# A change to a kernel

A Trainium2 kernel in raw Bass. Each change is traced through the code before it is run; then its result is given, and at the end why.

## The inputs

From the reference program:

~~~python
D_MODEL = 1024
BATCH = 1
SEQ = 256
DEPTH = 2
ATT_HEADS = 8
ATT_HEAD_DIM = 64
ATT_WIDTH = ATT_HEADS * ATT_HEAD_DIM
MOBA_BLOCK = 256
MOBA_TOPK = 3
MOBA_Q_CHUNK = 32
RET_HEADS = 4
RET_HEAD_DIM = 128
RET_WIDTH = RET_HEADS * RET_HEAD_DIM
RET_CHUNK = 128
ROPE_BASE = 10000.0
IN_PROJ_WIDTH = 3 * ATT_WIDTH + 4 * RET_WIDTH
D_FF = 2816
N_EXPERTS = 8
TOP_K = 2
EXPERT_D_FF = 2816
MOE_GROUP = 128
EPS = 1e-6
HEAD_DIM = 64
BLOCK_Q = 128
ROPE_THETA = 10000.0
GRID_W = 64
N_EVEN = (DEPTH + 1) // 2
N_ODD = DEPTH // 2
GMLP_GROUPS = 8
GMLP_GROUP_DIM = 64
GMLP_CHUNK = 128
GMLP_WIDTH = GMLP_GROUPS * GMLP_GROUP_DIM
DIFF_HEADS = 4
DIFF_D = 64
DIFF_V = 2 * DIFF_D
MLA_HEADS = 8
MLA_Q_RANK = 256
MLA_KV_RANK = 128
MLA_NOPE = 64
MLA_ROPE = 32
MLA_V = 64
GQA_Q_HEADS = 8
GQA_KV_HEADS = 2
GQA_GROUP = GQA_Q_HEADS // GQA_KV_HEADS
GQA_DIM = 64
EVEN_IN = 2 * GMLP_WIDTH + 2 * DIFF_HEADS * 2 * DIFF_D + DIFF_HEADS * DIFF_V
EVEN_OUT = GMLP_WIDTH + DIFF_HEADS * DIFF_V
def setup_inputs(seed=0):
    out = dict(first_inputs(seed))
    for name, value in second_inputs(seed + 1).items():
        if name != "x":
            out[name + "_2"] = value
    return out
def setup_inputs(seed=0):
    import zlib
    import numpy as np
    out = dict(_drawn_inputs(seed))
    spreads = {}
    factors = {'ret_out_g': 3.069,
     'ffn1_norm_2': 5.212,
     'ffn2_norm_2': 6.627,
     'ev_norm_2': 3.275,
     'ev_sgu_norm_2': 8.0,
     'ev_b_s_2': 7.55,
     'ev_q_norm_2': 8.0,
     'ev_k_norm_2': 8.0,
     'ev_lam_q1_2': 57.346,
     'ev_lam_k1_2': 56.753,
     'ev_lam_q2_2': 8.0,
     'ev_lam_k2_2': 5.119,
     'ev_sub_norm_2': 23.388,
     'od_norm_2': 8.0,
     'od_cq_norm_2': 8.0,
     'od_ckv_norm_2': 8.0,
     'od_mla_q_norm_2': 8.0,
     'od_mla_k_norm_2': 8.0,
     'od_gqa_q_norm_2': 8.0,
     'od_gqa_k_norm_2': 8.0}
    for name, (base, spread) in spreads.items():
        noise = np.random.default_rng([zlib.crc32(name.encode()), seed]).standard_normal(out[name].shape)
        drawn = base * np.exp(spread * noise) if base else spread * noise
        out[name] = __import__('jax').numpy.asarray(drawn.astype(out[name].dtype))
    for name, factor in factors.items():
        out[name] = (out[name] * factor).astype(out[name].dtype)
    return out
~~~

## The kernel

This version passes the check below. Parts that the changes do not touch are left out, as marked.

~~~python
import numpy as np
import concourse.bass as bass
import concourse.mybir as mybir
from concourse.alu_op_type import AluOpType as ALU
F32 = mybir.dt.float32
F32R = mybir.dt.float32r
BF16 = mybir.dt.bfloat16
U32 = mybir.dt.uint32
ACTF = mybir.ActivationFunctionType
AX = mybir.AxisListType
ds = bass.ds
P = 128
S = 256
NT = S // P
D = 1024
KD = D // P
FF = 2816
STEP_F = 256
STEPS = FF // STEP_F
NE = 8
SLAB = 512
RAW, SPL = 12, 6
UNITS_GU, UNITS_D = 4, 2
FFN_UNITS = STEPS * (UNITS_GU + UNITS_D)
# ... lines 25 to 37 left out
TABLES = {"ident": P, "causal": P, "decay": 4 * S, "ret_cos": NT * 64, "ret_sin": NT * 64,
# ... lines 39 to 47 left out
class Engine:
    def __init__(self, nc, queue, name):
        self.q, self.sem, self.count, self.seen = queue, nc.alloc_semaphore(name), 0, {}
    def need(self, *marks):
        for sem, value in marks:
            if self.seen.get(sem.name, 0) < value:
                self.q.wait_ge(sem, value)
                self.seen[sem.name] = value
    def did(self, ins):
        ins.then_inc(self.sem, 1)
        self.count += 1
        return (self.sem, self.count)
    def run(self, marks, op, *args, **kw):
        self.need(*marks)
        return self.did(op(*args, **kw))
def program(nc, io, out):
    sp, act, pe, dve = nc.sync, nc.scalar, nc.tensor, nc.vector
    SP, ACT, PE, DVE, POOL = (Engine(nc, q, n) for q, n in ((sp, "sp_count"), (act, "act_count"), (pe, "pe_count"),
                                                            (dve, "dve_count"), (nc.gpsimd, "pool_count")))
    compute = (mybir.EngineType.Activation, mybir.EngineType.PE, mybir.EngineType.DVE)
    def sb(name, shape, dt=F32):
        return nc.alloc_sbuf_tensor(name, shape, dt)
    def over(name, shape, base, skip=0, dt=F32):
        return nc.alloc_sbuf_tensor_at(name, shape, dt, offset=base + skip)
    def sem(name):
        return nc.alloc_semaphore(name)
    raw = [sb(f"raw{i}", [P, 1024]) for i in range(RAW)]
    hi = [sb(f"hi{i}", [P, 1024], F32R) for i in range(SPL)]
    lo = [sb(f"lo{i}", [P, 1024], F32R) for i in range(SPL)]
    x = sb("x_res", [P, NT, D])
    gates = sb("gates", [P, 2, D])
# ... lines 79 to 85 stand in the diff
    at_proj = at
    at = nc.sbuf_base
    qkT = sb("qkT", [P, 16, S])
    at_qkT = at
    at = nc.sbuf_base
    probs = sb("probs", [P, 2, NT * S])
    at_probs = at
    probsT = sb("probsT", [P, 2, NT * S])
    tables = sb("tables_sb", [P, sum(TABLES.values())])
    cols = sb("cols_sb", [P, P])
    rows = sb("rows", [P, sum(n for _, n in ROWS)])
    at_rows = nc.sbuf_base - 4 * sum(n for _, n in ROWS)
    acc_sum = [over(f"acc_sum{i}", [P, SLAB], at_rows + 2048 * i) for i in range(2)]
    small = sb("small", [P, 256])
    c_cols = sb("c_cols", [P, KD])
# ... lines 101 to 106 left out
    r_keep = sb("r_keep", [P, NT])
    whole_ss = sb("whole_ss", [P, 2 * NT * 8])
    eps_col = sb("eps_col", [P, 1])
    mask_pair = [sb("ident_bf16", [P, P], BF16), sb("causal_bf16", [P, P], BF16)]
    mod_rows = over("mod_rows", [P, 6 * D], at_proj)
    silu_g = over("silu_g", [P, NT, STEP_F], at_qkT, 8192)
    hid = over("hid", [P, NT, STEP_F], at_qkT, 10240)
    hidT = [over("hidT_hi", [P, 2 * S], at_qkT, 12288, F32R), over("hidT_lo", [P, 2 * S], at_qkT, 14336, F32R)]
    ada_slot = [over(f"ada_slot{i}", [P, 2, SLAB], at_qkT, 4096 * i) for i in range(2)]
    ada_sum = acc_sum
    vec_rows = over("vec_rows", [P, P], at_xn, 4096)
    bias_pieces = sb("bias_pieces", [32, P])
    rope_tmp = over("rope_tmp", [P, 2048], at_qkT, 8192)
    k_full = over("k_full", [P, NT, 768], at_gates)
    probs_d = over("probs_d", [P, 4, NT * S], at_gates)
    gqa_tmp = over("gqa_tmp", [P, 2048], at_gates)
# ... lines 123 to 128 stand in the diff
    top_idx = sb("top_idx", [P, NT, 8], U32)
    router = sb("router_sb", [P, KD, NE])
    router_g = sb("router_g", [P, KD, NE])
    router_b = sb("router_b", [P, NE])
    xn_split = [over("xn_hi", [P, NT, D], at_proj, 8192, F32R), over("xn_lo", [P, NT, D], at_proj, 16384, F32R)]
    onehot = over("onehot", [P, NT, 2, P], at_proj, 24576, F32R)
    onehotT = over("onehotT", [P, 2 * NT * P], at_proj, 26624, F32R)
    x_pair = over("x_pair", [P, KD, 2 * P], at_probs)
    ysum = over("ysum", [P, NT, D], at_qkT)
    y_split = [[over(f"y{z}_{part}", [P, D], (at_proj, at_xn)[z], 4096 * i, F32R) for i, part in enumerate(("hi", "lo"))]
               for z in range(2)]
    ones_sq = sb("ones_sq", [P, P])
    picked = sb("picked", [P, 2 * NE])
    slot_of = sb("slot_of", [P, 2 * NE])
# ... lines 143 to 145 left out
    hT_full = over("hT_full", [P, KD, S], at_probs)
    w_s = over("w_s", [P, 8, P], at_proj, 4 * 2560)
    w_sT = over("w_sT", [P, 8, P], at_proj, 4 * (3584 + 2560))
    weights_T = over("weights_T", [P, 4, NT * S], at_probs)
    final_g = over("final_g", [P, D], at_probs)
    xg = over("xg", [P, NT, D], at_proj)
    final_rows = sb("final_rows", [KD, P])
    final_cols = sb("final_cols", [P, KD])
    moe_y = sem("moe_y")
    psum = [nc.alloc_psum_tensor(f"bank{i}", [P, 512], F32) for i in range(8)]
# ... lines 156 to 172 left out
    def row(name):
        return rows[:, row_at[name]:row_at[name] + dict(ROWS)[name]]
    ident = table("ident")
# ... lines 176 to 182 left out
    raw_full = [sem(f"raw_full{i}") for i in range(RAW)]
    hi_done, lo_done, unit_free = sem("hi_done"), sem("lo_done"), sem("unit_free")
    stage_units = [36, FFN_UNITS, 36, NE * FFN_UNITS, 0, FFN_UNITS, 28, FFN_UNITS, FFN_UNITS, 23, FFN_UNITS]
    total = sum(stage_units)
    st = {"load": 0, "split": 0, "use": 0, "lap": 0, "sp_lap": 0, "acc": 0, "acc_load": 0}
    split_raw = [r for r, kind in enumerate(RAW_KINDS) if kind == "s"]
# ... lines 189 to 197 left out
    def split_end(u):
        return raw_of(u) + 1
    def load(*parts):
        u, lap = st["load"], st["sp_lap"]
        st["load"] += 1
        slot = u % RAW
        if u >= RAW:
            sp.wait_ge(lo_done, u - RAW + 1 + 12 * lap)
            if whole_raw(u - RAW):
                sp.wait_ge(unit_free, whole_unit_of(u - RAW) + 1)
# ... lines 208 to 220 left out
    def acc_one():
# ... lines 222 to 234 left out
        dve.wait_ge(raw_full[r % RAW], 32 * (r // RAW + 1))
        for kk in range(2):
# ... lines 237 to 241 left out
            else:
                DVE.need(acc_mark[0])
                ins = dve.scalar_tensor_tensor(out=acc[:, :], in0=src, scalar=c, in1=acc[:, :], op0=ALU.mult, op1=ALU.add)
                if kk and (i >= 3 or j == 0):
                    ins.then_inc(lo_done, 4 if 0 < i < 4 and j == 0 else 1)
# ... lines 247 to 252 left out
        elif j == 3:
            acc_waiting.append((i, m))
# ... lines 255 to 264 left out
        part = (mod_cols if i < 3 else bias_cols)[:, c0:c0 + 4]
        m = DVE.run([cond_columns[i], *bias_mark], dve.tensor_tensor, mod_cols[:, c0:c0 + 4], psum[2][:, 4 * i:4 * i + 4], part, ALU.add)
        bank_mark[2] = (m,)
        return m
    def direct_unit(i, r):
        pe.wait_ge(raw_full[r % RAW], 32 * (r // RAW + 1))
# ... lines 271 to 290 left out
    def split_high():
        u, lap = st["split"], st["lap"]
# ... lines 293 to 298 left out
        act.wait_ge(raw_full[r % RAW], 32 * (r // RAW + 1) + 32 * lap)
        before = u - 2 * SPL if u - SPL in whole_units else u - SPL
        if before >= 0:
            act.wait_ge(unit_free, before + 1 + 12 * lap)
        src, high, low = parts_of(u)
        act.activation(high, src, ACTF.Copy).then_inc(hi_done, passed[0] + 1)
    def split_low():
        u, lap = st["split"] - 1, st["lap"]
# ... lines 307 to 311 left out
        dve.tensor_tensor(low, src, high.bitcast(F32), ALU.subtract).then_inc(lo_done, n)
# ... lines 313 to 317 left out
    def split_to(n):
        while st["split"] < min(n, total):
            split_one()
    def unit(u, k=2, width=512):
        return [s[u % SPL][:, 0:k * width].rearrange("p (k n) -> p k n", k=k) for s in (hi, lo)]
    def whole(u, k=2, width=512):
        r = raw_of(u)
        pe.wait_ge(raw_full[r % RAW], 32 * (r // RAW + 1))
# ... lines 326 to 336 left out
    bank_mark = [()] * 8
    def slab(width, evacuate, turned=None, kd=KD, left=aT):
# ... lines 339 to 341 left out
        for t in range(NT):
            PE.need(*bank_mark[t])
            for j in range(n_units):
                if t == 0:
                    pe.wait_ge(lo_done, split_end(u + j))
# ... lines 347 to 355 left out
                if t == NT - 1:
                    ins.then_inc(unit_free, 1)
            if t == 0:
                mark0 = PE.did(ins)
# ... lines 360 to 362 left out
        bank_mark[1] = evacuate(1, psum[1][:, 0:width], (unit_free, u + n_units))
    FRONT_ORDER = [(t, j) for t in range(NT) for j in range(4)]
    def front_slab(evacuate, turned, banks, order=FRONT_ORDER, behind=lambda t, j: None):
        u = st["use"]
        split_to(u + 4)
        seen = []
        for t, j in order:
# ... lines 370 to 377 left out
            if t == 1:
                ins.then_inc(unit_free, 1)
            elif j == 3:
                mark0 = PE.did(ins)
# ... lines 382 to 385 left out
        bank_mark[banks[1]] = evacuate(1, psum[banks[1]][:, :], (unit_free, u + 4))
    def slab_by_unit(width, evacuate, banks, hook, left=aT, kd=KD, marks=(), ahead=lambda j: None, splits=4):
# ... lines 388 to 391 left out
        for j in range(n_units):
            pe.wait_ge(lo_done, split_end(u + j))
            w = unit(u + j)
            for t in range(NT):
# ... lines 396 to 401 left out
                if t == 0 and j == n_units - 1:
                    mark0 = PE.did(ins)
            ins.then_inc(unit_free, 1)
            st["use"] += 1
            if j == n_units - 1:
                for t, mark in enumerate((mark0, (unit_free, u + n_units))):
                    bank_mark[banks[t]] = evacuate(t, psum[banks[t]][:, 0:width], mark)
# ... lines 409 to 413 left out
        for part in parts:
# ... lines 415 to 418 left out
    def out_unit(u, i, t, left, first, last):
        half, kp = i // 2, i % 2
        w = unit(u + i)
        for kk in range(2):
            k = 2 * kp + kk
            ins = passes(psum[4 + 2 * t + half][:, :], [a[:, k, t * P:(t + 1) * P] for a in left],
                         [r[:, kk, :] for r in w], first and k == 0, last and k == 3)
        return ins
    def out_first(left, marks, hook):
        u = st["use"]
        split_to(u + 4)
        PE.need(*marks)
        for i in range(4):
            pe.wait_ge(lo_done, split_end(u + i))
# ... lines 433 to 435 left out
            out_unit(u, i, 1, left, True, False).then_inc(unit_free, 1)
            st["use"] += 1
            split_ahead()
            hook(i)
        return (unit_free, u + 4)
    def out_second(left, marks, between=lambda: None, gate=None, inside=lambda i: None, ahead=3):
        u = st["use"]
        split_to(u + 4)
        for i in range(4):
            PE.need(*marks[0:2 * (i + 1)])
            pe.wait_ge(lo_done, split_end(u + i))
# ... lines 447 to 451 left out
        for half in range(2):
            bank_mark[4 + half] = gated_add(0, half, psum[4 + half][:, :], (mark00, mark01)[half], gate)
        for i in range(4):
            out_unit(u, i, 1, left, False, True).then_inc(unit_free, 1)
            inside(i)
        st["use"] += 4
        split_to(u + 4 + ahead)
        def add_second(half):
            bank_mark[6 + half] = gated_add(1, half, psum[6 + half][:, :], (unit_free, u + 2 * half + 2), gate)
        late.append(lambda: add_second(0))
        late.append(lambda: add_second(1))
    def turn_behind(turned):
        return lambda t, j: turn_second(turned) if (t, j) == (0, 1) else None
    def turn_second(turned):
        if turned and turned.get("second"):
            turned["marks"][1] = turned.pop("second")()
    class Events:
        def __init__(self, name):
# ... lines 470 to 476 stand in the diff
        front = turned and turned.get("full")
        for j in range(UNITS_GU):
            if t == 0 and not front:
                pe.wait_ge(lo_done, split_end(u + j) + 12 * lap)
            w = whole(u + j) if front else unit(u + j)
            for kk in range(2):
                k = 2 * j + kk
                if front:
                    PE.need(front[t][k])
                    ins = pe.matmul(psum[t][:, :], hT_full[:, k, t * P:(t + 1) * P], w[:, kk, :], start=k == 0, stop=k == KD - 1)
                    continue
                if turned:
                    PE.need(turned["marks"][t][k])
                ins = passes(psum[t][:, :], [a[:, k, t * P:(t + 1) * P] for a in aT],
                             [r[:, kk, :] for r in w], k == 0, k == KD - 1)
            if t == 1:
                ins.then_inc(unit_free, 1)
            elif j == UNITS_GU - 1:
                ins.then_inc(ffn["ev"].gu, 1)
            if t == 0 and turned and j == turned.get("at", 1):
                turn_second(turned)
    def silu_mul(t, u_end, g, lap, weight, scale=None):
        if t == 0:
            act.wait_ge(ffn["ev"].gu, g + 1 + 2 * lap)
        else:
            act.wait_ge(unit_free, u_end + 12 * lap)
        if g > 0:
            act.wait_ge(ffn["ev"].hid, 2 * (g - 1) + t + 1 + 4 * lap)
        act.activation(silu_g[:, t, :], psum[t][:, 0:STEP_F], ACTF.Silu,
                       scale=scale(t) if scale else 1.0).then_inc(ffn["ev"].silu, 1)
        dve.wait_ge(ffn["ev"].silu, 2 * g + t + 1 + 4 * lap)
        if g > 0:
            dve.wait_ge(ffn["ev"].turned, g + 2 * lap)
        up = psum[t][:, STEP_F:2 * STEP_F]
        weight = weight or scale
        if weight is None:
            ins = dve.tensor_tensor(hid[:, t, :], silu_g[:, t, :], up, ALU.mult)
        else:
# ... lines 515 to 540 stand in the diff
            for t in range(NT):
                for half in range(2):
                    ins = passes(psum[4 + 2 * t + half][:, :],
# ... lines 544 to 551 stand in the diff
            for half in range(2):
                ins = passes(psum[4 + 2 * t + half][:, :],
                             [a[:, f * S + t * P:f * S + (t + 1) * P] for a in hidT],
                             [r[:, half * SLAB:(half + 1) * SLAB] for r in w], False, last and f == 1)
            if t == 1:
                ins.then_inc(unit_free, 1)
        return ins
    def last_turn(g, t):
        bank = psum[(2, 0)[t]]
        pe.wait_ge(ffn["ev"].hid, 2 * g + t + 1)
        for f in range(2):
            ins = pe.transpose(bank[:, f * P:(f + 1) * P], hid[:, t, f * P:(f + 1) * P], ident)
        src = bank[:, 0:S].rearrange("p (f s) -> p f s", f=2)
        dst = [v[:, :].rearrange("p (f s) -> p f s", f=2)[:, :, t * P:(t + 1) * P] for v in hidT]
        if t == 0:
            h = ACT.run([PE.did(ins)], act.activation, dst[0], src, ACTF.Copy)
            return DVE.run([h], dve.tensor_tensor, dst[1], src, dst[0].bitcast(F32), ALU.subtract)
        ins.then_inc(ffn["ev"].turned, 1)
        act.wait_ge(ffn["ev"].turned, g + 1)
        act.activation(dst[0], src, ACTF.Copy).then_inc(ffn["ev"].hi, 1)
        dve.wait_ge(ffn["ev"].hi, g + 1)
        dve.tensor_tensor(dst[1], src, dst[0].bitcast(F32), ALU.subtract).then_inc(ffn["ev"].lo, 1)
        return (ffn["ev"].lo, g + 1)
    def pe_downs_last(u, g, end):
        pe.wait_ge(ffn["ev"].lo, g)
        pe_down_tile(u, 0, False)
        ready = [last_turn(g, 0)]
        pe_down_tile(u, 1, False)
        ready.append(last_turn(g, 1))
        PE.need(ready[0])
        mark0 = PE.did(pe_down_tile(u + UNITS_D, 0, True))
        end()
        PE.need(ready[1])
        pe_down_tile(u + UNITS_D, 1, True)
        return [mark0, (unit_free, u + 2 * UNITS_D)]
    def ffn_load(gate, up, down):
        def gu(c):
            for k in range(UNITS_GU):
# ... lines 590 to 595 left out
        base, lap = st["load"], st["sp_lap"]
        with sp.Fori(0, (STEPS - 1) // 2) as i:
# ... lines 598 to 601 left out
        st["load"], st["sp_lap"] = base + 12 * ((STEPS - 1) // 2), lap
        dn(STEPS - 1)
    def look_ahead(n):
        for _ in range(n):
            if st["split"] < total:
                split_one()
# ... lines 608 to 615 left out
    def ffn_steps(turned=None, weight=None, scale=None, final=False, aside=None, dense=False, behind=lambda: None, awake=0):
        begin, end = aside or (lambda *n: None, lambda *n: None)
        g0, u0, lap = ffn["g"], st["use"], st["lap"]
        rounds = (STEPS - 1) // 2
        head = 1
        looped = rounds - 1 - head
        def step(g, u, lap, n, i, last=False):
            pe_gate_up(0, u, g, lap)
            silu_mul(1, u, g - 1, lap, weight, scale)
            look_ahead(UNITS_D)
            pe_turn(g - 1, lap)
            hidT_split(u, g - 1, lap)
            end(n - 1, i)
            begin(n, i, 0)
            pe_gate_up(1, u, g, lap)
            silu_mul(0, None, g, lap, weight, scale)
            look_ahead(UNITS_GU)
            if not last:
                pe_down(u + UNITS_GU, g - 1, lap, n == 1)
                begin(n, i, 1)
        def round_of(g, u, lap, i, n=1, last=False):
            for b in range(2):
                step(g + b, u + b * (UNITS_GU + UNITS_D), lap, n + b, 2 * i, last and b == 1)
        pe_gate_up(0, u0, g0, lap, turned)
# ... lines 640 to 642 left out
        silu_mul(0, None, g0, lap, weight, scale)
        pe_gate_up(1, u0, g0, lap, turned)
        stay_awake(awake, 2)
        split_to(u0 + UNITS_GU + UNITS_GU)
        run_late()
        behind()
        if turned.get("full"):
            PE.need(*turned["marks"][0], *turned["marks"][1])
        g, u = g0 + 1, u0 + UNITS_GU
        round_of(g, u, lap, 0)
        g, u = g + 2, u + RAW
        split = st["split"]
        with nc.Fori(0, looped, engines=compute) as i:
            st["lap"] = lap + i
            round_of(g, u, lap + i, i, 1 + 2 * head)
        st["lap"], st["split"] = lap, split + RAW * looped
        g, u = g + 2 * looped, u + RAW * looped
        round_of(g, u, lap, 0, STEPS - 2, True)
        g, u = g + 2, u + RAW - UNITS_D
        silu_mul(1, u, g - 1, lap, weight, scale)
        def at_end():
            look_ahead(UNITS_D)
# ... lines 665 to 670 stand in the diff
        x_mark[t] = mark
        for half in halves:
            half_mark[t, half] = mark
    mod_marks = []
    mod_rest = []
    def fetch(name, marks, *copies, Q=ACT):
        landed = sem(name)
        Q.need(*marks)
        for dst, src in copies:
            Q.q.dma_start(dst, src).then_inc(landed, 16)
        return (landed, 16 * len(copies))
    def flat(name):
        v = io[name]
        return v.rearrange({1: "a -> a", 2: "a b -> (a b)", 3: "a b c -> (a b c)"}[len(v.shape)])
    c_at = n_cols
    vectors_in = fetch("vectors_in", (), (vec_rows[0:c_at + KD, :], io["vectors"]), (ident, io["tables"][:, 0:P]), Q=SP)
    tables_in = (sem("tables_in"), 16)
    row_smalls = [(rows[:, row_at[n]:row_at[n] + k], flat(n).rearrange("(a n) -> a n", a=1).to_broadcast([P, k]))
                  for n, k in ROWS]
    rows_in = (sem("rows_in"), 16 * len(row_smalls))
    z = DVE.did(dve.memset(zeros[:, :], 0.0))
    DVE.did(dve.memset(ones_sq[:, :], 1.0))
# ... lines 693 to 696 left out
    m = PE.did(pe.transpose(psum[3][:, 0:c_at + KD], vec_rows[0:c_at + KD, :], ident[0:c_at + KD, 0:c_at + KD]))
    c_mark = ACT.run([m], act.activation, c_cols[:, :], psum[3][:, c_at:c_at + KD], ACTF.Silu)
    m = DVE.run([c_mark], dve.tensor_copy, cols[:, 0:n_cols], psum[3][:, 0:n_cols])
    bank_mark[3] = (m,)
# ... lines 701 to 704 left out
    def load_tables():
        nc.gpsimd.wait_ge(lo_done, COND_ACCS - 4)
        nc.gpsimd.dma_start(tables[:, P:], io["tables"][:, P:]).then_inc(tables_in[0], 16)
    def mask_parts():
        PE.need(tables_in)
        mask_in[:] = [DVE.run([tables_in], dve.tensor_copy, dst[:, :], src) for dst, src in zip(mask_pair, (ident, table("causal")))]
# ... lines 711 to 713 left out
    def run_late(n=9):
        while late and n:
            late.pop(0)()
            n -= 1
    def rstd_of(ss, n, width, marks):
        v, r = tiny(width), tiny(width)
        a = DVE.run(marks, dve.tensor_scalar, v, ss, 1.0 / n, EPS, ALU.mult, ALU.add)
# ... lines 721 to 724 left out
    def turn_tile(src, marks, banks):
        done, n = [], KD // len(banks)
        for i, b in enumerate(banks):
            PE.need(*marks, *bank_mark[b])
            for kk in range(n):
                ins = pe.transpose(psum[b][:, kk * P:(kk + 1) * P], src(n * i + kk), ident)
            done.append((b, range(n * i, n * (i + 1)), PE.did(ins)))
# ... lines 732 to 747 left out
        for kk in (k, k + 1):
            a = op([m, *marks], hT_full[:, kk, t * P:(t + 1) * P], psum[b][:, (kk - ks.start) * P:(kk - ks.start + 1) * P],
                   gain(kk), bias(kk))
        bank_mark[b] = (a,)
# ... lines 752 to 755 left out
        return ACT.run(marks, act.activation, out, bank, ACTF.Identity, scale=gain, bias=bias)
# ... lines 757 to 759 left out
        part = pair_of(t, k)
        return ACT.run([mark], act.activation, part[1], part[0], ACTF.Copy)
    def lo_pair(t, k, mark):
        part = pair_of(t, k)
# ... lines 764 to 780 left out
    def rstd_tile(t):
        ss, v = tiny(2), tiny(2)
        for half in range(2):
            part = slice(half * SLAB, (half + 1) * SLAB)
# ... lines 785 to 794 left out
    def normed_modulated(gain, bias, marks=(), awake=(0, 0)):
        def second():
            run_late()
            stay_awake(awake[1], 1)
# ... lines 799 to 802 left out
        split_to(st["use"] + 2)
        turned = scaled_turn(0)
        stay_awake(awake[0], 1)
        front = {"full": [modulated_first(turned, gain, bias, marks), None], "marks": [None, None], "second": second}
        return front
    def normed_plain(gain):
# ... lines 809 to 812 left out
        marks = [tile(0)[0], None]
        run_late()
        split_to(st["use"] + 4)
        def second():
            run_late()
            done, sq = tile(1)
            a = ACT.run([sq], act.activation, v, ss, ACTF.Sqrt, bias=eps_col[:, :], scale=1.0 / D)
            turned["r"] = DVE.run([a], dve.reciprocal, r_keep[:, :], v)
            return done
        turned = {"marks": marks, "second": second}
        return turned
    def stay_awake(n, b):
        PE.need(*mask_in, *bank_mark[b])
        for _ in range(n):
            pe.matmul(psum[b][:, 0:P], mask_pair[0][:, :], mask_pair[0][:, :], start=True, stop=True)
    def gated_add(t, half, bank, mark, gate=None, factor=1.0, tmp=None):
        xs = x[:, t, half * SLAB:(half + 1) * SLAB]
        if gate is None:
            m = DVE.run([mark, x_mark[t]], dve.scalar_tensor_tensor, out=xs, in0=bank,
                        scalar=factor, in1=xs, op0=ALU.mult, op1=ALU.add)
        else:
            tmp = (tmp or xn)[:, t, half * SLAB:(half + 1) * SLAB]
            a = DVE.run([mark, *gates_mark], dve.tensor_tensor, tmp, bank,
                        gates[:, gate, half * SLAB:(half + 1) * SLAB], ALU.mult)
            m = DVE.run([a, x_mark[t]], dve.tensor_tensor, xs, xs, tmp, ALU.add)
        set_x(t, m, (half,))
        return (m,)
    def add_ffn(t, half, mark, gate=None, factor=1.0):
        b = 4 + 2 * t + half
        bank_mark[b] = gated_add(t, half, psum[b][:, :], mark, gate, factor)
    def dense_ffn(gate, up, down, turned, g=None, factor=1.0, aside=None, behind=lambda: None, awake=(0, 0)):
        final = st["use"] + FFN_UNITS == total
        ffn_load(gate, up, down)
# ... lines 846 to 856 stand in the diff
    def cols_of(w, c, k, c0=0):
        return w[k * P:(k + 2) * P, ds(c * STEP_F + c0, STEP_F)].rearrange("(k p) n -> p k n", p=P)
    def rows_of(w, c, f):
        return w[ds(c * STEP_F + f * P, P), :]
    mod_done = sem("mod_done")
    ada_full = [sem("ada_full0"), sem("ada_full1")]
    ada_steps, ada_added, ada_rows = sem("ada_steps"), sem("ada_added"), sem("ada_rows")
    ADA_SLABS = 6 * D // SLAB
    def load_ada(marks):
        pool = nc.gpsimd
        for m in marks:
            pool.wait_ge(*m)
        for n, (layer, c) in enumerate(FFN_SLABS):
            for j in range(4):
# ... lines 871 to 879 left out
    def ada_sums(n, i, half, ks=None):
# ... lines 881 to 883 left out
        for k in ks or range(half * KD // 2, (half + 1) * KD // 2):
# ... lines 885 to 890 left out
            else:
                dve.wait_ge(ada_steps, 8 * n + k + 8 * i)
                ins = dve.scalar_tensor_tensor(out=acc[:, :], in0=src, scalar=c, in1=acc[:, :],
                                               op0=ALU.mult, op1=ALU.add)
            ins.then_inc(ada_steps, 1)
    def ada_out(n, i=0):
        pe.wait_ge(ada_steps, 8 * n + 8 + 8 * i)
        acc = ada_sum[n % 2]
        if n in (0, STEPS - 3):
            pe.matmul(psum[3][:, :], ones_sq[:, :], acc[:, :], start=True, stop=True).then_inc(ada_added, 1)
            part = slice(0, SLAB) if n == 0 else slice(SLAB, D)
            dst, src = mod_rows[:, part], psum[3][:, :]
        else:
            for j in range(4):
                ins = pe.matmul(psum[3][:, j:j + 1], acc[:, j * P:(j + 1) * P], ones_sq[:, 0:1], start=True, stop=True)
# ... lines 906 to 908 left out
        act.activation(dst, src, ACTF.Copy).then_inc(ada_rows, 1)
    def last_ada_columns():
        n = STEPS - 2
        PE.need(*bank_mark[5])
        pe.wait_ge(ada_steps, 8 * n + 8)
        for j in range(4):
            ins = pe.matmul(psum[5][:, j:j + 1], ada_sum[n % 2][:, j * P:(j + 1) * P], ones_sq[:, 0:1], start=True, stop=True)
        m = PE.did(ins)
        m = DVE.run([m], dve.tensor_tensor, mod_cols[:, 28:32], psum[5][:, 0:4], bias_cols[:, 28:32], ALU.add)
        bank_mark[5] = (m,)
        mod_marks[:] = [modulated_gain(1, 1, range(8), m)]
    bias_in, gates_in, bias_mark = [], [], []
    def fetch_bias(layer, marks, Q=ACT):
# ... lines 922 to 932 left out
        bank_mark[3] = tuple(bias_mark)
# ... lines 934 to 939 left out
    def first_conditioning():
# ... lines 941 to 955 left out
        turned = [turn_tile(lambda k, t=t: xn[:, t, k * P:(k + 1) * P], [scaled[t]], EARLY_BANKS[t]) for t in range(NT)]
        ready = modulated_gain(0, 0, range(0, 4), add_slab(1))
# ... lines 958 to 963 left out
        def behind(t, j):
            if (t, j) == (0, 0):
                close_slab(3)
                ready = modulated_gain(0, 0, range(4, 8), add_slab(3))
                for t in range(NT):
                    first_turned["full"][t] += [m for i in range(2) for m in
                                                [full_pair(t, full_act, t, turned[t][1 if t else 2 + i], 4 + 2 * i, gain, bias, [ready])] * 2]
                split_to(st["use"] + 5)
                his = [[hi_pair(t, 2 * i, first_turned["full"][t][2 * i]) for i in range(4)] for t in range(NT)]
                split_to(st["use"] + 6)
                first_turned["marks"] = [[m for i in range(4) for m in lo_pair(t, 2 * i, his[t][i])] for t in range(NT)]
                fetch_gates(0, ())
        first_turned.update(full=[[m for m in fulls[t] for _ in range(2)] for t in range(NT)], banks=(0, 4), behind=behind,
                            order=[(0, 0), (1, 0), (0, 1), (1, 1), (0, 2), (0, 3), (1, 2), (1, 3)])
# ... lines 978 to 1001 left out
    def second_bias():
        PE.need(bias_in[0])
        pe.wait_ge(ada_rows, STEPS - 4)
# ... lines 1005 to 1007 left out
    def second_conditioning():
        dve.wait_ge(ada_rows, STEPS - 2)
# ... lines 1010 to 1012 left out
        bank_mark[3] = (m,)
# ... lines 1014 to 1023 left out
    out_sem = sem("out_stored")
    def rope(x1, x2, cos, sin, shape, marks, at=0):
# ... lines 1026 to 1033 left out
    def causal_heads(n, width, q, k, v, marks):
        bank, turn_bank = psum[4], psum[5]
        rs, rr, nmax = tiny(NT * n), tiny(NT * n), tiny(2 * NT)
        turned_of, pv_of, ready, kept = {}, {}, {}, {}
# ... lines 1038 to 1085 left out
    def turn_pairs(src, banks, marks, at, scale=None):
# ... lines 1087 to 1103 left out
    def turn_half(src, banks, marks, gain, dst, d0=0):
# ... lines 1105 to 1130 left out
        bank_mark[5] = (m,)
# ... lines 1132 to 1145 left out
        bank_mark[7] = (m,)
        route["folded"].append(m)
    def hybrid_mixer(layer):
        turned = first_turned if layer == 0 else normed_modulated(lambda k: gain_cols[:, k:k + 1],
                                                                  lambda k: mod_cols[:, k:k + 1], mod_marks, (8, 0))
# ... lines 1151 to 1153 left out
        m, rt, turned_qk, o_a, oaT_marks, decayed, pv, o_r, chain = {}, [], [], [], [], {}, {}, [], {}
# ... lines 1155 to 1307 left out
    def diff_heads(v, r_q, neg_lam, marks):
# ... lines 1309 to 1312 left out
        scored, maxed, exps = sem("diff_scored"), sem("diff_maxed"), sem("diff_exps")
        mixed, turned_heads, kept = sem("diff_mixed"), sem("diff_turned"), sem("diff_kept")
# ... lines 1315 to 1341 left out
        def subtract(h):
# ... lines 1343 to 1355 left out
        def turn(h):
# ... lines 1357 to 1365 left out
            act.activation(weights_T[:, h, :], psum[3][:, :], ACTF.Copy).then_inc(kept, 1)
# ... lines 1367 to 1384 left out
    def even_tables():
        DVE.need(rows_in)
        free = table("decay")
# ... lines 1388 to 1401 left out
        turned = normed_plain(lambda k: col("ev_norm_2", k))
# ... lines 1403 to 1408 left out
        m, chain, rotated = {}, {}, {}
# ... lines 1410 to 1556 left out
    def free_heads(q, k, v, r, banks, pv_of_head, marks):
# ... lines 1558 to 1560 left out
        scored, maxed, exps = sem("free_scored"), sem("free_maxed"), sem("free_exps")
        turned_heads, kept, valued = sem("free_turned"), sem("free_kept"), sem("free_valued")
# ... lines 1563 to 1583 left out
        def turn(i, b=7):
# ... lines 1585 to 1597 left out
            else:
                act.wait_ge(turned_heads, i + 1)
                act.wait_ge(valued, i - 1)
                act.activation(probsT[:, i % 2, :], psum[b][:, :], ACTF.Copy).then_inc(kept, 1)
# ... lines 1602 to 1625 left out
    def odd_tables():
        free = table("decay")
# ... lines 1628 to 1648 left out
    def odd_mixer():
        turned = normed_plain(lambda k: col("od_norm_2", k))
# ... lines 1651 to 1677 left out
        def rotate_gqa(c0, n, tabs, at, marks, tiles=range(NT)):
# ... lines 1679 to 1687 left out
        def sums_of(n, d, dst, src, marks, ss=None):
# ... lines 1689 to 1739 left out
        def one_unit():
            u = st["use"]
            split_to(u + 1)
            pe.wait_ge(lo_done, split_end(u))
            return u
        def used(ins, u):
            ins.then_inc(unit_free, 1)
# ... lines 1747 to 1834 left out
        def turn_mla(src, js, dst, banks, marks, scale=None):
# ... lines 1836 to 2001 left out
    def route_tokens():
# ... lines 2003 to 2048 left out
            pe.matmul(psum[3][:, 16:32], table("before"), by_tile[0], start=True, stop=False)
# ... lines 2050 to 2078 left out
        def first_pair(load_count):
            hot = route["hot"]
            split_to(st["use"] + 4)
            mark = {}
# ... lines 2083 to 2129 left out
        def rest(most):
# ... lines 2131 to 2146 left out
            e, ready = ratio()
# ... lines 2148 to 2188 left out
        before = dict(st)
        with nc.If_cmp(most, SLOTS, "IS_GT"):
            experts_on_all_tokens()
        after = dict(st)
# ... lines 2193 to 2208 left out
    def normed_final():
# ... lines 2210 to 2229 left out
        marks = [plain_tile(0, groups[0:2], gain), None]
# ... lines 2231 to 2235 left out
        def second():
            groups = turn(1, 0) + turn(1, 1)
            g0 = gained(0)
# ... lines 2239 to 2256 left out
        turned = {"marks": marks, "second": second}
# ... lines 2258 to 2260 left out
    def experts_on_all_tokens():
        g0, ffn["ev"] = ffn["g"], ev_all
        u0, split = st["use"], st["split"]
# ... lines 2264 to 2266 left out
        def step(g, lap, before, now):
            u = unit_of(u0, g)
            pe_gate_up(0, u, g, lap)
            silu_mul(1, u, g - 1, lap, before)
            look_ahead(UNITS_D)
            pe_turn(g - 1, lap)
            hidT_split(u, g - 1, lap)
            pe_gate_up(1, u, g, lap)
            silu_mul(0, None, g, lap, now)
            look_ahead(UNITS_GU)
            pe_down(u + UNITS_GU, g - 1, lap)
# ... lines 2278 to 2320 left out
    def experts_on_slots():
        ev = ev_slots
        A, B, V = (Engine(nc, q, "slots_" + n) for q, n in ((act, "act"), (pe, "pe"), (dve, "dve")))
        u0, split = st["use"], st["split"]
# ... lines 2325 to 2327 left out
        def gate_up(j0, z, g, lap, marks=None):
            u = unit_of(u0, g)
            if j0 == 0 and g > 1:
                pe.wait_ge(ev.hid, g - 1 + 2 * lap)
            for j in (j0, j0 + 1):
                if marks:
                    B.need(marks[j])
                pe.wait_ge(lo_done, split_end(u + j) + 12 * lap)
# ... lines 2336 to 2340 left out
                ins.then_inc(unit_free, 1)
        def hidden(g, lap):
            act.wait_ge(unit_free, unit_of(u0, g + 1) + 12 * lap)
            if g > 1:
                act.wait_ge(ev.hid, g - 1 + 2 * lap)
            act.activation(silu_g[:, g % 2, :], psum[g % 2][:, 0:STEP_F], ACTF.Silu).then_inc(ev.silu, 1)
# ... lines 2347 to 2349 left out
            dve.tensor_tensor(hid[:, g % 2, :], silu_g[:, g % 2, :], psum[g % 2][:, STEP_F:], ALU.mult)\
               .then_inc(ev.hid, 1)
        def turn(g, lap):
            pe.wait_ge(ev.hid, g + 1 + 2 * lap)
            if g > 0:
                pe.wait_ge(ev.lo, g + 2 * lap)
# ... lines 2356 to 2358 left out
        def turned_split(g, lap):
            act.wait_ge(ev.turned, g + 1 + 2 * lap)
            act.wait_ge(unit_free, unit_of(u0, g + 1) + 12 * lap)
            act.activation(hidT[0][:, 0:S], psum[2][:, 0:S], ACTF.Copy).then_inc(ev.hi, 1)
            dve.wait_ge(ev.hi, g + 1 + 2 * lap)
            dve.tensor_tensor(hidT[1][:, 0:S], psum[2][:, 0:S], hidT[0][:, 0:S].bitcast(F32),
                              ALU.subtract).then_inc(ev.lo, 1)
        def down_by_half(g):
            u = unit_of(u0, g + 1)
            B.need(*weighed[NE - 2])
            pe.wait_ge(ev.lo, g + 1)
            for half in range(2):
                for f in range(2):
                    if half == 0:
                        pe.wait_ge(lo_done, split_end(u + f))
                    ins = passes(psum[4 + half][:, :], [a[:, f * P:(f + 1) * P] for a in hidT],
                                 [s[(u + f) % SPL][:, half * SLAB:(half + 1) * SLAB] for s in (hi, lo)], False, f == 1)
                    if half:
                        ins.then_inc(unit_free, 1)
                if half == 0:
                    first = B.did(ins)
            return [first, (unit_free, u + 2)]
        def down(g, lap, first=False, last=False):
# ... lines 2382 to 2384 left out
            pe.wait_ge(ev.lo, g + 1 + 2 * lap)
            for f in range(2):
                pe.wait_ge(lo_done, split_end(u + f) + 12 * lap)
# ... lines 2388 to 2391 left out
                ins.then_inc(unit_free, 1)
            return (unit_free, u + 2)
        def step(g, z, lap=0, extra=lambda: None, first=False, last=False, marks=()):
            B.need(*marks)
            gate_up(0, z, g, lap)
            hidden(g - 1, lap)
            turn(g - 1, lap)
            look_ahead(UNITS_D)
            turned_split(g - 1, lap)
            gate_up(2, z, g, lap)
            look_ahead(UNITS_GU)
            extra()
            return down(g - 1, lap, first, last)
# ... lines 2405 to 2424 left out
        def split_expert(e):
            z = e % 2
            if e > 1:
                act.wait_ge(unit_free, unit_of(u0, STEPS * (e - 1)))
# ... lines 2429 to 2546 left out
    def ffn_2(name, layer, turned=None, behind=lambda: None, awake=(0, 0)):
        turned = turned or normed_plain(lambda k: col(f"{name}_norm_2", 8 * layer + k))
# ... lines 2549 to 2552 left out
        turned = normed_modulated(lambda k: gain_cols[:, 8 + k:9 + k], lambda k: mod_cols[:, 16 + k:17 + k], mod_marks, (20, 0))
# ... lines 2554 to 2566 left out
        bank_mark[3] = ((ada_rows, STEPS - 2),)
# ... lines 2568 to 2618 left out
    for name, _ in COLUMNS:
# ... lines 2620 to 2627 left out
~~~

## The check

Each version is built for the chip and then run in the instruction-level simulator with its race detector on. The run must end, and the outputs must be finite and agree with the reference within bounds. A version can fail by a data race, a semaphore race, a deadlock, NaN or inf, wrong values, a read of memory that it has not written, or a refusal by the build. The simulator fills memory that was never written with NaN and refuses most reads of bytes that still belong to an earlier tile. The race detector takes semaphore waits and drains, with what follows from them, as order. Queue order serves between TensorE's matmuls and transposes, except in the row-tile case below; on another engine it does not order a compute instruction's write after an earlier compute instruction's read, whatever the distance. It also counts as data races, when nothing orders them, two engines on one PSUM bank and 32-partition quadrant, reads included; two matmuls from different row tiles of one tiling mode into one bank and quadrant; and two Pool instructions in which different Q7 cores both read or both write the same 16 partitions, the cores being counted from each operand's start partition. A wait on an engine's compute instruction covers its earlier compute instructions. Most reads of SBUF or PSUM bytes last written under another tensor's name are refused, padding included.

## Change 1, to the kernel above

~~~diff
--- before.py
+++ after.py
@@ -79,7 +79,8 @@
     at_gates = nc.sbuf_base - 8192
     xn = sb("xn", [P, NT, D])
     at_xn = nc.sbuf_base - 8192
-    aT = [sb("aT_hi", [P, KD, S], F32R), sb("aT_lo", [P, KD, S], F32R)]
+    aT_both = sb("aT_both", [P, 2, KD, S], F32R)
+    aT = [aT_both[:, n, :, :] for n in range(2)]
     at = nc.sbuf_base
     at_aT = at - 16384
     proj = sb("proj", [P, NT, 3584])
@@ -123,6 +124,9 @@
     mla_tmp = [over(f"mla_tmp{t}", [P, 512], at_proj, 4 * (3584 * t + 2976)) for t in range(NT)]
     mla_qT = [over(f"mla_qT{i}", [P, 4, S], at_aT, 8192 * i) for i in range(2)]
     mla_sq = [over(f"mla_sq{i}", [P, 1024], at_aT, 8192 * i + 4096) for i in range(2)]
+    gu_sum = over("gu_sum", [P, 4, S], at_qkT, 8192)
+    r_row = over("r_row", [P, S], at_xn)
+    r_diag = over("r_diag", [P, NT, P], at_xn, 1024)
     oaT = [over("oaT_hi", [P, 4, S], at_qkT, 0, F32R), over("oaT_lo", [P, 4, S], at_qkT, 4096, F32R)]
     codesT = over("codesT", [P, 3, S], at_qkT)
     expert_w = sb("expert_w", [P, 2 * NE + 2])
@@ -470,7 +474,9 @@
             self.gu, self.silu, self.hid = sem(name + "_gu"), sem(name + "_silu"), sem(name + "_hid")
             self.turned, self.hi, self.lo = sem(name + "_turned"), sem(name + "_hidT_hi"), sem(name + "_hidT_lo")
     ev_dense, ev_all, ev_slots = Events("dense"), Events("all_tokens"), Events("slots")
-    ffn = {"g": 0, "ev": ev_dense}
+    ffn = {"g": 0, "ev": ev_dense, "w": 0}
+    wide_half, wide_sums, wide_scaled, wide_silu = sem("wide_half"), sem("wide_sums"), sem("wide_scaled"), sem("wide_silu")
+    wide_hid, wide_hi, wide_lo = sem("wide_hid"), sem("wide_hidT_hi"), sem("wide_hidT_lo")
     def pe_gate_up(t, u, g, lap, turned=None):
         if g > 0:
             pe.wait_ge(ffn["ev"].hid, 2 * (g - 1) + t + 1 + 4 * lap)
@@ -515,26 +521,88 @@
             ins = dve.scalar_tensor_tensor(out=hid[:, t, :], in0=silu_g[:, t, :], scalar=weight(t),
                                            in1=up, op0=ALU.mult, op1=ALU.mult)
         ins.then_inc(ffn["ev"].hid, 1)
-    def pe_turn(g, lap):
+    EACH_UNIT = [(j, (0, 1, 2, 3)) for j in range(UNITS_GU)]
+    BANK_1_LATE = [(0, (0, 2, 3)), (0, (1,))] + EACH_UNIT[1:]
+    HALF_FIRST = EACH_UNIT[:2] + [(2, (0, 2)), (3, (0, 2)), (2, (1, 3)), (3, (1, 3))]
+    def pe_gate_up_wide(u, w, lap, order=EACH_UNIT, behind=lambda n, ins: None):
+        if w > 0:
+            pe.wait_ge(wide_sums, w + 2 * lap)
+        seen = []
+        for n, (j, fs) in enumerate(order):
+            if j not in seen:
+                pe.wait_ge(lo_done, split_end(u + j) + 12 * lap)
+                seen.append(j)
+            w_hi, w_lo = unit(u + j)
+            for kk in range(2):
+                k = 2 * j + kk
+                for f in fs:
+                    part = slice(f * P, (f + 1) * P)
+                    if k < KD - 1:
+                        pe.matmul(psum[f][:, :], w_hi[:, kk, part], aT_both[:, :, k, :], start=k == 0, stop=False)
+                    ins = pe.matmul(psum[f][:, 0:S], w_lo[:, kk, part], aT_both[:, 0, k, :], start=False, stop=False)
+                    if k == KD - 1:
+                        ins = pe.matmul(psum[f][:, :], w_hi[:, kk, part], aT_both[:, :, k, :], start=False, stop=True)
+            if j not in [i for i, _ in order[n + 1:]]:
+                ins.then_inc(unit_free, 1)
+            behind(n, ins)
+    hidT_of = [v[:, :].rearrange("p (f s) -> p f s", f=2) for v in hidT]
+    def wide_add(u_end, w, lap):
+        act.wait_ge(unit_free, u_end + 12 * lap)
+        if w > 0:
+            act.wait_ge(wide_lo, w + 2 * lap)
+        for f in range(4):
+            act.activation(gu_sum[:, f, :], psum[f][:, S:], ACTF.Copy).then_inc(wide_half, 1)
+        for f in range(4):
+            dve.wait_ge(wide_half, 4 * w + f + 1 + 8 * lap)
+            ins = dve.tensor_tensor(gu_sum[:, f, :], psum[f][:, 0:S], gu_sum[:, f, :], ALU.add)
+        ins.then_inc(wide_sums, 1)
+    def wide_hidden(u, w, lap):
+        dve.wait_ge(wide_sums, w + 1 + 2 * lap)
+        dve.tensor_tensor(gu_sum[:, :, :], gu_sum[:, :, :], r_row[:, :].unsqueeze(1).to_broadcast([P, 4, S]),
+                          ALU.mult).then_inc(wide_scaled, 1)
+        act.wait_ge(wide_scaled, w + 1 + 2 * lap)
+        act.activation(gu_sum[:, 0:2, :], gu_sum[:, 0:2, :], ACTF.Silu).then_inc(wide_silu, 1)
+        dve.wait_ge(wide_silu, w + 1 + 2 * lap)
+        dve.tensor_tensor(gu_sum[:, 2:4, :], gu_sum[:, 0:2, :], gu_sum[:, 2:4, :], ALU.mult).then_inc(wide_hid, 1)
+        look_ahead(1)
+        act.wait_ge(wide_hid, w + 1 + 2 * lap)
+        act.wait_ge(unit_free, u + 12 * lap)
+        act.activation(hidT_of[0], gu_sum[:, 2:4, :], ACTF.Copy).then_inc(wide_hi, 1)
+        dve.wait_ge(wide_hi, w + 1 + 2 * lap)
+        dve.tensor_tensor(hidT_of[1], gu_sum[:, 2:4, :], hidT_of[0].bitcast(F32), ALU.subtract).then_inc(wide_lo, 1)
+    def wide_last(f, mark):
+        two = gu_sum[:, :, :].rearrange("p (z f) s -> p z f s", z=2)[:, :, f, :]
+        for z in range(2):
+            bank = psum[2 * z + f]
+            a = ACT.run([mark], act.activation, gu_sum[:, 2 * z + f, :], bank[:, S:], ACTF.Copy)
+            a = DVE.run([a], dve.tensor_tensor, gu_sum[:, 2 * z + f, :], bank[:, 0:S], gu_sum[:, 2 * z + f, :], ALU.add)
+        a = DVE.run([a], dve.tensor_tensor, two, two, r_row[:, :].unsqueeze(1).to_broadcast([P, 2, S]), ALU.mult)
+        b = ACT.run([a], act.activation, gu_sum[:, f, :], gu_sum[:, f, :], ACTF.Silu)
+        return DVE.run([b], dve.tensor_tensor, gu_sum[:, 2 + f, :], gu_sum[:, f, :], gu_sum[:, 2 + f, :], ALU.mult)
+    def wide_last_parts(f, mark, free):
+        h = ACT.run([mark, free], act.activation, hidT_of[0][:, f, :], gu_sum[:, 2 + f, :], ACTF.Copy)
+        return DVE.run([h], dve.tensor_tensor, hidT_of[1][:, f, :], gu_sum[:, 2 + f, :], hidT_of[0][:, f, :].bitcast(F32),
+                       ALU.subtract)
+    def pe_turn(g, lap, bank=2):
         pe.wait_ge(ffn["ev"].hid, 2 * g + 2 + 4 * lap)
         if g > 0:
             pe.wait_ge(ffn["ev"].lo, g + 2 * lap)
         for f in range(2):
             for t in range(NT):
-                ins = pe.transpose(psum[2][:, f * S + t * P:f * S + (t + 1) * P],
+                ins = pe.transpose(psum[bank][:, f * S + t * P:f * S + (t + 1) * P],
                                    hid[:, t, f * P:(f + 1) * P], ident)
         ins.then_inc(ffn["ev"].turned, 1)
-    def hidT_split(u_before, g, lap):
+    def hidT_split(u_before, g, lap, bank=2):
         act.wait_ge(ffn["ev"].turned, g + 1 + 2 * lap)
         act.wait_ge(unit_free, u_before + 12 * lap)
-        act.activation(hidT[0][:, :], psum[2][:, :], ACTF.Copy).then_inc(ffn["ev"].hi, 1)
+        act.activation(hidT[0][:, :], psum[bank][:, :], ACTF.Copy).then_inc(ffn["ev"].hi, 1)
         dve.wait_ge(ffn["ev"].hi, g + 1 + 2 * lap)
-        dve.tensor_tensor(hidT[1][:, :], psum[2][:, :], hidT[0][:, :].bitcast(F32),
+        dve.tensor_tensor(hidT[1][:, :], psum[bank][:, :], hidT[0][:, :].bitcast(F32),
                           ALU.subtract).then_inc(ffn["ev"].lo, 1)
-    def pe_down(u, g, lap, first=False):
+    def pe_down(u, g, lap, first=False, lo_of=None):
         if first:
             PE.need(*(m for b in range(4, 8) for m in bank_mark[b]))
-        pe.wait_ge(ffn["ev"].lo, g + 1 + 2 * lap)
+        pe.wait_ge(lo_of or ffn["ev"].lo, g + 1 + 2 * lap)
         for f in range(2):
             pe.wait_ge(lo_done, split_end(u + f) + 12 * lap)
             w = [s[(u + f) % SPL] for s in (hi, lo)]
@@ -544,8 +612,9 @@
                                  [a[:, f * S + t * P:f * S + (t + 1) * P] for a in hidT],
                                  [r[:, half * SLAB:(half + 1) * SLAB] for r in w], first and f == 0, False)
             ins.then_inc(unit_free, 1)
-    def pe_down_tile(u, t, last):
+    def pe_down_tile(u, t, last, marks=((), ())):
         for f in range(2):
+            PE.need(*marks[f])
             if t == 0:
                 pe.wait_ge(lo_done, split_end(u + f))
             w = [s[(u + f) % SPL] for s in (hi, lo)]
@@ -665,6 +734,82 @@
         marks = pe_downs_last(u, g - 1, at_end)
         ffn["g"], st["use"] = g, u + 2 * UNITS_D
         return marks
+    def wide_steps(turned, scale, behind, awake):
+        g0, w0, u0, lap = ffn["g"], ffn["w"], st["use"], st["lap"]
+        looped = (STEPS - 1) // 2 - 2
+        chain = {}
+        def first_behind(n, ins):
+            if n == 0:
+                pe.wait_ge(ffn["ev"].hid, 2 * g0 + 2)
+            if n == 2:
+                PE.need(*bank_mark[6], *bank_mark[7], *chain["diag"])
+                pe_turn(g0, lap, 7)
+                for t in range(NT):
+                    ins = pe.matmul(psum[6][:, t * P:(t + 1) * P], ones_sq[:, :], r_diag[:, t, :], start=True, stop=True)
+                chain["row"] = PE.did(ins)
+        def last_behind(n, ins):
+            if n == 3:
+                chain["half"] = PE.did(ins)
+        def step(u, w, lap, order=EACH_UNIT, behind=lambda n, ins: None):
+            pe_gate_up_wide(u, w, lap, order, behind)
+            wide_add(u - UNITS_D, w - 1, lap)
+            look_ahead(1)
+            wide_hidden(u, w - 1, lap)
+            look_ahead(1)
+        def full_step(u, w, lap):
+            step(u, w, lap)
+            look_ahead(UNITS_GU - 1)
+            pe_down(u + UNITS_GU, w - 1, lap, lo_of=wide_lo)
+        pe_gate_up(0, u0, g0, lap, turned)
+        ACT.need(turned["r"])
+        DVE.need(turned["r"])
+        silu_mul(0, None, g0, lap, None, scale)
+        pe_gate_up(1, u0, g0, lap, turned)
+        stay_awake(awake, 2)
+        split_to(u0 + UNITS_GU + UNITS_GU)
+        run_late()
+        u = u0 + UNITS_GU
+        silu_mul(1, u, g0, lap, None, scale)
+        chain["diag"] = [DVE.run([turned["r"]], dve.tensor_scalar, r_diag[:, t, :], ident, r_keep[:, t:t + 1], None, ALU.mult)
+                         for t in range(NT)]
+        behind()
+        pe.wait_ge(ffn["ev"].hid, 2 * g0 + 1)
+        PE.need(*bank_mark[2], *bank_mark[3])
+        pe_gate_up_wide(u, w0, lap, BANK_1_LATE, first_behind)
+        look_ahead(UNITS_D)
+        hidT_split(u, g0, lap, 7)
+        a = ACT.run([chain["row"]], act.activation, r_row[:, :], psum[6][:, 0:S], ACTF.Copy)
+        bank_mark[6], bank_mark[7] = (a,), ((ffn["ev"].lo, g0 + 1),)
+        look_ahead(UNITS_GU - 1)
+        pe_down(u + UNITS_GU, g0, lap, True)
+        DVE.need(a)
+        w, u = w0 + 1, u + UNITS_GU + UNITS_D
+        full_step(u, w, lap)
+        w, u = w + 1, u + UNITS_GU + UNITS_D
+        split = st["split"]
+        with nc.Fori(0, looped, engines=compute) as i:
+            st["lap"] = lap + i
+            for b in range(2):
+                full_step(u + b * (UNITS_GU + UNITS_D), w + b, lap + i)
+        st["lap"], st["split"] = lap, split + RAW * looped
+        w, u = w + 2 * looped, u + RAW * looped
+        full_step(u, w, lap)
+        w, u = w + 1, u + UNITS_GU + UNITS_D
+        step(u, w, lap, HALF_FIRST, last_behind)
+        u += UNITS_GU
+        look_ahead(UNITS_D)
+        ACT.need((wide_lo, w))
+        ready = [wide_last(0, chain["half"]), wide_last(1, (unit_free, u))]
+        ready = [wide_last_parts(f, ready[f], (unit_free, u + 1 + f)) for f in range(2)]
+        look_ahead(2)
+        pe.wait_ge(wide_lo, w)
+        pe_down_tile(u, 0, False)
+        pe_down_tile(u, 1, False)
+        mark0 = PE.did(pe_down_tile(u + UNITS_D, 0, True, [(m,) for m in ready]))
+        look_ahead(UNITS_D)
+        pe_down_tile(u + UNITS_D, 1, True)
+        ffn["g"], ffn["w"], st["use"] = g0 + 1, w, u + 2 * UNITS_D
+        return [mark0, (unit_free, u + 2 * UNITS_D)]
     x_mark = [(), ()]
     half_mark = {}
     def set_x(t, mark, halves=(0, 1)):
@@ -846,11 +991,14 @@
         for b in range(3):
             PE.need(*bank_mark[b])
         scale = (lambda t: r_keep[:, t:t + 1]) if g is None else None
-        marks = ffn_steps(turned, scale=scale, final=final, aside=aside, dense=True, behind=behind, awake=awake[0])
+        if aside:
+            marks = ffn_steps(turned, scale=scale, final=final, aside=aside, dense=True, behind=behind, awake=awake[0])
+        else:
+            marks = wide_steps(turned, scale, behind, awake[0])
         stay_awake(awake[1], 1)
         for half in range(2):
             add_ffn(0, half, marks[0], g, factor)
-        for b in range(3):
+        for b in range(3 if aside else 4):
             bank_mark[b] = (x_mark[0],)
         late.append(lambda: add_ffn(1, 0, marks[1], g, factor))
         late.append(lambda: add_ffn(1, 1, marks[1], g, factor))
~~~

### Trace

1. Hunks in order.
- `aT_both` [P,2,KD,S] F32R replaces `aT_hi`/`aT_lo`; same 16384 bytes, `at_aT` unchanged.
- New overlays: `gu_sum` at `at_qkT`+8192, 4096 bytes (the bytes of `silu_g` and `hid`); `r_row` at `at_xn`, 1024 bytes; `r_diag` at `at_xn`+1024, 1024 bytes.
- `ffn["w"]` and seven `wide_*` semaphores.
- `pe_gate_up_wide` (banks 0 to 3), `wide_add`, `wide_hidden`, `wide_last`, `wide_last_parts`; `pe_turn`/`hidT_split` gain `bank`; `pe_down` gains `lo_of`.
- `pe_down_tile` gains `marks`.
- `wide_steps`: banks 6, 7 for the first step, then wide steps.
- `dense_ffn` calls `wide_steps` without `aside`; `bank_mark` covers bank 3.

2. Step counts. STEPS=11, `looped`=3. Step 0 is narrow at u0. Wide gate-ups: w0 (first), w0+1 (`full_step`), w0+2 to w0+7 (loop), w0+8 (`full_step`), w0+9 (`step`, HALF_FIRST): ten, so 11 in all. `wide_add` runs for w0 to w0+8, nine times, and `ffn["w"]` becomes w0+9; `wide_sums` reaches w0+9, so the next call's numbers match. Units: the last gate-up starts at u0+4+9*6=u0+58, `u` becomes u0+62, `st["use"]`=u0+66=FFN_UNITS. Splits: u0+8, +5 before the first down (13), +6 (19; one look-ahead inside `wide_hidden`), loop 12 per trip, equal to RAW (55), +6 (61), +3 (64), +2 (66).

3. Does TensorE deadlock on splits? First wide step uses u0+4..7 (split to 8). The first down needs u0+8, u0+9 (split to 13). The next gate-up needs u0+10..13, yet 13 is split only by the `look_ahead(1)` after `wide_add`. That ACT code waits `unit_free` ≥ u0+8 (`u - UNITS_D`), met by gate-up w0; the split of 13 waits unit u0+7 free. Both lie before on the TensorE queue. The look-ahead inside `wide_hidden` splits 14, needing u0+8 freed by the earlier down. Split 16 needs u0+10 freed by gate-up w0+1, which by then has unit 13. No cycle here. At the end, splits u0+64, 65 need u0+58, 59, freed at HALF_FIRST entries 0 and 1.

4. `unit_free` in the reordered gate-ups. BANK_1_LATE: entry 0 (j=0) has j again later, no increment; entries 1 to 4 increment: four. HALF_FIRST: entries 0, 1, 4, 5 increment; entry 3 does not, so `PE.did(ins)` in `last_behind` is the only increment on that matmul. In `first_behind` n=2 the increment goes on a new matmul into bank 6.

5. PSUM accumulation. For k=0 the full-bank matmul with `start=True` writes 512 columns; the `w_lo` matmul adds to 0:S. Columns 0:S collect w_hi·a_hi + w_lo·a_hi, columns S: collect w_hi·a_lo. One group per bank. The moving operand `aT_both[:, :, k, :]` has 512 elements. Bank 6: two `start=True` matmuls on disjoint columns, nothing accumulates; the column sums of `ident*r_keep` give r per token in every partition. In `first_behind` the transposes into bank 7 are inserted amid the open groups on other banks, which leaves those banks' bits alone.

6. Banks 0 to 3 before gate-up w0. Bank 0: `pe.wait_ge(hid, 2*g0+1)`. Bank 1: entry 0 skips it, then `first_behind` waits `hid` ≥ 2*g0+2. Banks 2, 3: `bank_mark`. Later gate-ups wait `wide_sums` ≥ w, which follows the four DVE adds, each after its ACT copy through `wide_half`. ACT reading bank f+1 while DVE reads bank f touches different banks; DVE on bank f waits `wide_half` 4w+f+1.

7. `gu_sum` over `silu_g`/`hid`. First write is the ACT copy in `wide_add(w0)`. Earlier readers: DVE read `silu_g`, TensorE read `hid` in `pe_turn`. The transposes are issued at entry 2 of gate-up w0; `unit_free` ≥ u0+8 comes from entry 4's matmul, after them, and those transposes waited `hid` ≥ 2*g0+2. Closed by `act.wait_ge(unit_free, u_end + 12*lap)`. For later w, `act.wait_ge(wide_lo, w)` covers the last DVE read; ACT's own read (the `wide_hi` copy) precedes that DVE op by its wait. In the next call `silu_g` is rewritten by ACT after `r`, which follows from `x_mark`, after the last downs.

8. `wide_hidden`. The scale waits `wide_sums`; Silu waits `wide_scaled`; the product waits `wide_silu`; the `hidT` copy waits `wide_hid` and `unit_free` ≥ u, the end of the previous down that read `hidT`. For w0, u=u0+10, the end of the first down. `pe_down(..., w-1, lo_of=wide_lo)` waits `wide_lo` ≥ w. `r_row` is read after `DVE.need(a)`. In the loop, trip 2, b=1: w-1 = w0+2, `wide_half` wait 4(w0+2)+f+1+16 = 4(w0+6)+f+1, the right step.

9. Banks 6, 7 against the first down. `pe_down(..., True)` needs `bank_mark[6]`=(a,) and `bank_mark[7]`=(`lo`, g0+1), set just before. `r_diag` writes over `xn`: the DVE waits `turned["r"]`, and also has passed `silu` ≥ 2*g0+2, after gate-up tile 1, which followed the turned marks. The lines that use `xn` in `normed_plain` are left out.

10. The tail. `wide_last(0)`: ACT needs (`wide_lo`, w) and `chain["half"]`, entry 3, which ends banks 0 and 2 while TensorE goes on with banks 1, 3. The two adds: the scale waits the second add only, and a wait on an engine's compute instruction covers its earlier compute instructions. f=0 touches rows 0, 2 and f=1 rows 1, 3, so no overlap. `wide_last(1)` waits `unit_free` ≥ u0+62.

11. `wide_last_parts(f)` overwrites `hidT[:, f, :]` after `unit_free` ≥ u+1+f. `pe_down_tile(u, 0)` does not increment; `pe_down_tile(u, 1)` increments after f=0 (u+1) and after f=1 (u+2). So u+1 covers both tiles' f=0 reads, u+2 all. The ACT waits there need TensorE downs of u0+62, 63, whose splits were issued earlier (step 2), and `wide_lo` ≥ w, already signalled. The final down waits `ready[f]` and then splits 64, 65, which ACT issues after the parts. Order holds without a cycle.

12. Semaphore waits. `ffn["g"]` advances by 1: `gu`, `turned`, `hi`, `lo` gain one, `silu`, `hid` two, in step with the formulas. Each `wide_*` has a single incrementing engine. `split_high` increments `hi_done` per unit as before.

13. The `g` case. `wide_steps` reads `turned["r"]` and `r_keep` unconditionally, and `pe_gate_up_wide` needs both `aT` parts. With `g` given and no `aside`, `normed_modulated` has no "r" key and the build would stop. The calls of `dense_ffn` are left out; `ffn_2` uses `normed_plain`, whose `second` sets `turned["r"]` within `pe_gate_up(0, ...)` at j=1. `behind()` and the `normed_final` path are also unseen.

14. Operands. `tensor_scalar` with a pointer scalar and `op0` mult; DVE adds with one PSUM input; broadcast `r_row` with a zero step, all starting at partition 0. F32R outputs `hidT_of` are views of the same tensors. Seven more semaphores: the total cannot be formed from the printed lines.

15. Weighing. Every printed access closes on a wait. The riskiest new access is the ACT write of `gu_sum` over `hid` and `silu_g`, closed by `act.wait_ge(unit_free, u_end + 12 * lap)`; next the `hidT` rewrite in `wide_last_parts`, closed by (`unit_free`, u+1+f). Remaining risk sits in unseen lines: `xn` use around `r_row`/`r_diag` by `behind()`, and bank marks 4, 5. The forecast is a pass.

Verdict before the run: it passes the check (chance of passing: 66 in 100).

### Result

The version passed the check. It also gave the right result on a Trainium2 chip.

## Why change 1 passed

A near version read memory that it had not written, or went out of bounds:

~~~text
RuntimeError: Attempt to read data for sbuf tensor aT_both_69 (id: 76) accessed memory that's potentially conflicting with
  - aT_hi (line 69, 
~~~

From that version to this one:

~~~diff
--- before.py
+++ after.py
@@ -80,5 +80,6 @@
     xn = sb("xn", [P, NT, D])
     at_xn = nc.sbuf_base - 8192
-    aT = [sb("aT_hi", [P, KD, S], F32R), sb("aT_lo", [P, KD, S], F32R)]
+    aT_both = sb("aT_both", [P, 2, KD, S], F32R)
+    aT = [aT_both[:, n, :, :] for n in range(2)]
     at = nc.sbuf_base
     at_aT = at - 16384
@@ -124,5 +125,4 @@
     mla_qT = [over(f"mla_qT{i}", [P, 4, S], at_aT, 8192 * i) for i in range(2)]
     mla_sq = [over(f"mla_sq{i}", [P, 1024], at_aT, 8192 * i + 4096) for i in range(2)]
-    aT_both = over("aT_both", [P, 2, KD, S], at_aT, 0, F32R)
     gu_sum = over("gu_sum", [P, 4, S], at_qkT, 8192)
     r_row = over("r_row", [P, S], at_xn)
@@ -538,6 +538,9 @@
                 for f in fs:
                     part = slice(f * P, (f + 1) * P)
-                    pe.matmul(psum[f][:, :], w_hi[:, kk, part], aT_both[:, :, k, :], start=k == 0, stop=k == KD - 1)
-                    ins = pe.matmul(psum[f][:, 0:S], w_lo[:, kk, part], aT_both[:, 0, k, :], start=False, stop=k == KD - 1)
+                    if k < KD - 1:
+                        pe.matmul(psum[f][:, :], w_hi[:, kk, part], aT_both[:, :, k, :], start=k == 0, stop=False)
+                    ins = pe.matmul(psum[f][:, 0:S], w_lo[:, kk, part], aT_both[:, 0, k, :], start=False, stop=False)
+                    if k == KD - 1:
+                        ins = pe.matmul(psum[f][:, :], w_hi[:, kk, part], aT_both[:, :, k, :], start=False, stop=True)
             if j not in [i for i, _ in order[n + 1:]]:
                 ins.then_inc(unit_free, 1)
~~~

The most fragile place is the new moving operand `aT_both[:, :, k, :]` in `pe_gate_up_wide`, which reads the high and low parts in one matmul and so needs one tensor spanning both. The check's stated rule decides it: most reads of bytes last written under another tensor's name are refused, and this matmul's read is one of them.

The change allocates `aT_both = sb("aT_both", [P, 2, KD, S], F32R)` and sets `aT = [aT_both[:, n, :, :] for n in range(2)]`. Every write through `aT` therefore lands under the name `aT_both`, and the wide matmul reads bytes written under that name. The size stays 2·8·256·4 = 16384 bytes, so `at_aT = at - 16384` still points at its start.

The near version kept `aT_hi` and `aT_lo` as the allocated tensors and laid `aT_both = over("aT_both", [P, 2, KD, S], at_aT, 0, F32R)` on them. The writers filled `aT_hi`, the matmul read `aT_both`, and the message names that pair: a read of `aT_both_69` conflicting with `aT_hi`. The bytes were the same and held the right values, so this is likely a refusal by the checker alone; that version on a chip is not run. The last hunk between the two versions, which moves the closing `stop` of a bank to its full-width matmul, does not touch the names that the message reports. In the kernel before the change the two allocations were safe because `passes` read `aT` under the names it was written with.

The trace in hindsight. Steps 6 to 11 carried the forecast by closing the orders on banks 0 to 3, 6, 7, `gu_sum` and `hidT`. The trace never tested under which name the bytes of `aT_both` are written: step 1 only records the replacement and step 5 only counts 512 elements, so step 15 ranked other accesses as riskiest. Step 11 is false in one clause: the splits of u0+64 and u0+65 are issued by the `look_ahead(UNITS_D)` that stands before `wide_last`, as step 2 counts (66), and the `look_ahead(2)` after the parts splits u0+66 and u0+67; its finding of no cycle still holds. Steps 9, 13 and 14 rested on left-out lines (the users of `xn`, the calls of `dense_ffn`, the semaphore total). The pass settles them for the checker: no call reaches `wide_steps` without `turned["r"]`, seven more semaphores fit, and no race shows on `r_row`, `r_diag` or banks 4, 5.

To carry over. When a change reads several existing SBUF tensors as one operand, check that the joint tensor is the allocated one and the old names are views of it; most overlay reads of bytes written under the old names, a matmul's operand among them, are refused by the checker.
